# A change to a kernel

A Trainium2 kernel in Tile. Each change is traced through the code before it is run; then its result is given, and at the end why.

## The inputs

From the reference program:

~~~python
D_MODEL = 1024
BATCH = 1
SEQ = 512
DEPTH = 1
DEC_BATCH = 8
DEC_SEQ = 1
PAST_LEN = 4096
PAGE_SIZE = 128
RET_HEADS = 4
RET_DK = 128
RET_DV = 128
GDN_HEADS = 4
GDN_DK = 128
GDN_DV = 128
CONV_W = 4
D_FF = 2816
CHUNK = 64
ROPE_BASE = 10000.0
EPS = 1e-6
RET_QK = RET_HEADS * RET_DK
RET_V = RET_HEADS * RET_DV
GDN_QK = GDN_HEADS * GDN_DK
GDN_V = GDN_HEADS * GDN_DV
CONV_DIM = 2 * GDN_QK + GDN_V
SPLITS = (RET_QK, RET_QK, RET_V, RET_V, CONV_DIM, GDN_V, GDN_HEADS, GDN_HEADS, D_MODEL, D_MODEL)
D_IN = sum(SPLITS)
kernel_name = "hybrid_retention_gdn_macaron_step"
_drawn_inputs = setup_inputs
def setup_inputs(seed: int = 0) -> dict:
    key = jax.random.key(seed)
    ks = iter(jax.random.split(key, 40))
    f32 = jnp.float32
    L = DEPTH
    def nrm(shape, scale):
        return scale * jax.random.normal(next(ks), shape, f32)
    def gain(n):
        return 1.0 + nrm((L, n), 0.02)
    return {
        "x_prompt": nrm((BATCH, SEQ, D_MODEL), 1.0),
        "x_sample": nrm((DEC_BATCH, DEC_SEQ, D_MODEL), 1.0),
        "state_ret": nrm((L, DEC_BATCH, RET_HEADS, RET_DK, RET_DV), 0.1),
        "state_gdn": nrm((L, DEC_BATCH, GDN_HEADS, GDN_DK, GDN_DV), 0.1),
        "state_conv": nrm((L, DEC_BATCH, CONV_W - 1, CONV_DIM), 1.0),
        "ffn1_pre_g": gain(D_MODEL),
        "ffn1_post_g": gain(D_MODEL),
        "ffn1_w_gate": nrm((L, D_MODEL, D_FF), D_MODEL ** -0.5),
        "ffn1_w_up": nrm((L, D_MODEL, D_FF), D_MODEL ** -0.5),
        "ffn1_w_down": nrm((L, D_FF, D_MODEL), D_FF ** -0.5),
        "mix_pre_g": gain(D_MODEL),
        "mix_post_g": gain(D_MODEL),
        "w_in": nrm((L, D_MODEL, D_IN), D_MODEL ** -0.5),
        "ret_norm_g": gain(RET_V),
        "gdn_conv_w": nrm((L, CONV_W, CONV_DIM), CONV_W ** -0.5),
        "gdn_a_log": jnp.log(jax.random.uniform(next(ks), (L, GDN_HEADS), f32, 1.0, 16.0)),
        "gdn_dt_bias": nrm((L, GDN_HEADS), 0.5),
        "gdn_norm_g": gain(GDN_DV),
        "w_ret_branch": nrm((L, RET_V, D_MODEL), RET_V ** -0.5),
        "w_gdn_branch": nrm((L, GDN_V, D_MODEL), GDN_V ** -0.5),
        "w_out": nrm((L, D_MODEL, D_MODEL), D_MODEL ** -0.5),
        "ffn2_pre_g": gain(D_MODEL),
        "ffn2_post_g": gain(D_MODEL),
        "ffn2_w_gate": nrm((L, D_MODEL, D_FF), D_MODEL ** -0.5),
        "ffn2_w_up": nrm((L, D_MODEL, D_FF), D_MODEL ** -0.5),
        "ffn2_w_down": nrm((L, D_FF, D_MODEL), D_FF ** -0.5),
    }
def setup_inputs(seed=0):
    import zlib
    import numpy as np
    out = dict(_drawn_inputs(seed))
    spreads = {}
    factors = {'ffn1_post_g': 3.809,
     'mix_post_g': 10.763,
     'ret_norm_g': 19.582,
     'gdn_norm_g': 25.565,
     'ffn2_pre_g': 17.769,
     'ffn2_post_g': 34.286}
    for name, (base, spread) in spreads.items():
        noise = np.random.default_rng([zlib.crc32(name.encode()), seed]).standard_normal(out[name].shape)
        drawn = base * np.exp(spread * noise) if base else spread * noise
        out[name] = __import__('jax').numpy.asarray(drawn.astype(out[name].dtype))
    for name, factor in factors.items():
        out[name] = (out[name] * factor).astype(out[name].dtype)
    return out
~~~

## The kernel

This version passes the check below. Parts that the changes do not touch are left out, as marked.

~~~python
import numpy as np
import concourse.bass as bass
import concourse.tile as tile
from concourse import mybir
from contextlib import ExitStack
F32 = mybir.dt.float32
F32R = mybir.dt.float32r
AF = mybir.ActivationFunctionType
ALU = mybir.AluOpType
AX = mybir.AxisListType
PSUM = bass.MemoryType.PSUM
DRAM = bass.MemoryType.DRAM
P = 128
D = 1024
KD = D // P
SEQ = 512
DEC = 8
TOK = SEQ + DEC
FF = 2816
KF = FF // P
H = 4
# ... lines 22 to 26 left out
HC = TOK // 2
HALVES = ((0, HC), (HC, HC))
PIECES, PW = 3, -(-HC // 3)
PIECE_AT = [i * (HC - PW) // (PIECES - 1) for i in range(PIECES)]
KH = KD // 2
PAD = CONV_W - 1
TURN = 48
WARM = 9
RAW_BUFS, SPLIT_BUFS, AHEAD = 2, 9, 2
SUM_LAG = 6
SLOTS = 68
# ... lines 38 to 45 stand in the diff
    ("finish_head", 1): {3: 1},
    ("finish_head", 2): {1: 2},
    ("finish_head", 3): {2: -1},
    ("finish_head", 6): {2: 1},
    ("finish_head", 7): {2: -1},
    ("first", 12): {1: 7},
    ("first", 30): {1: 2},
    ("first", 4): {1: 2},
    ("gdn_head", 0): {0: 3, 40: 5},
    ("gdn_head", 1): {0: 3, 51: 1, 52: -3},
    ("gdn_head", 2): {0: 3, 33: 5, 44: -5, 49: 2},
    ("gdn_head", 3): {0: 3},
    ("gdn_head", 4): {0: 3},
# ... lines 59 to 66 stand in the diff
    ("post", 4): {9: 2},
    ("pre_rms", 0): {0: 10},
    ("pre_rms", 1): {0: 3, 1: 4},
    ("pre_rms", 2): {0: -1, 1: 3},
    ("pre_rms", 3): {0: -1, 1: 3},
    ("pre_rms", 4): {0: -1, 1: 3},
    ("pre_rms", 5): {0: -1, 1: 3},
    ("pre_rms", 6): {0: -1, 1: 3},
# ... lines 75 to 83 left out
V_G1PRE, V_G1POST, V_MPRE, V_MPOST, V_G2PRE, V_G2POST = 0, 8, 16, 24, 32, 40
# ... lines 85 to 87 left out
def proj_order():
    order = [(GAB, 0)]
    for group in ((CK, CQ, CV), (RQ, RK, RV), (RG,), (GZ,)):
        order += [(kind, h) for h in range(H) for kind in group]
    for kind in (GR, GG):
        order += [(kind, m) for m in range(KD)]
    return order
# ... lines 95 to 103 stand in the diff
            if d in (0, KD - 1):
                out += rest + [(f"dn{f}", d, 0, 8)]
            else:
                out += rest
                if d % 2 == 0:
                    out += [("down7", f, d - 1, i) for i in range(7)]
        if f == 1:
# ... lines 111 to 118 left out
def stream(first):
    at = []
    for m in range(first, KF):
        for i, (_, _, place) in enumerate(SEVEN):
            if m == KF - 1 and i == 4:
                place = 6.5
            at.append((7 * m + place, m, i))
    return [(m, i) for _, m, i in sorted(at)]
class Both:
    def __init__(self, a, b):
        self.lists, self.n = (a, b), KF - KD
# ... lines 130 to 134 left out
class Kernel:
    def __init__(self, ctx, tc, a):
# ... lines 137 to 141 left out
        self.raw = pool("raw", bufs=RAW_BUFS)
        self.whl = pool("whl", bufs=SPLIT_BUFS)
        self.wk = pool("wk", bufs=2)
        self.sm = pool("small", bufs=8)
        self.ps = pool("ps", bufs=8, space=PSUM)
# ... lines 147 to 150 left out
        for u in self.unit_list:
            if u[0] not in ("seven", "down7"):
                g += 1
                self.group.append(g)
# ... lines 155 to 158 left out
            self.group.append(pairs[u[0:3]])
        self.group.append(g + 1)
        self.first_of = {}
        for j, g in enumerate(self.group):
            self.first_of.setdefault(g, j)
        self.loaded, self.begun = {}, {}
        self.split_done = {}
        self.raw_next = self.split_next = self.use_next = 0
        self.slots_used = 0
# ... lines 168 to 171 left out
        self.ahead = 0
# ... lines 173 to 175 left out
        self.leads = 0
        self.now = 0
    def spawn(self, gen):
        key = gen.__name__
        nth = self.spawned.get(key, 0)
        self.spawned[key] = nth + 1
        later = LATER.get((key, nth), {})
        self.tasks.append([self.now + later.get(0, 0), gen, later, 0])
    def tick(self):
        self.now += 1
        self.add_sums()
        self.prefetch()
        for t in list(self.tasks):
            if t[0] <= self.now:
                try:
                    steps = next(t[1])
                    if steps:
                        t[3] += 1
                        steps += t[2].get(t[3], 0)
                    t[0] = self.now + max(steps, 1)
                except StopIteration:
                    self.tasks.remove(t)
# ... lines 198 to 200 left out
    def name(self, s):
        self.n += 1
        return f"{s}_{self.n}"
    def slot(self, name, shape=(P, TOK), dt=F32):
        return self.big.tile(list(shape), dt, tag="b", name=self.name(name))
    def work(self, tag, n):
        bufs = {"t": 2, "s": 2, "u": 3, "v": 1, "q": 2, "c": 1}.get(tag, 1)
# ... lines 208 to 213 left out
        return self.ps.tile([P, 512], F32, tag="p", name=self.name(name))
    def dbank(self, name, n):
        return self.bank(name)[:, 0:n]
    def load_to(self, j):
        nc, a = self.nc, self.a
        while self.raw_next < min(self.group[min(j, len(self.unit_list))] + RAW_BUFS, self.group[-1]):
            u = self.unit_list[self.first_of[self.raw_next]]
            if u[0] == "seven":
                w, m = a[f"gu{u[1]}"], u[2]
                s1, s3, a22 = self.begun.pop((u[1], m), None) or self.begin_pair(u[1], m)
                t = self.raw.tile([P, KD, P], F32, tag="raw", name=self.name("raw"))
                nc.sync.dma_start(out=t, in_=w[2 * m])
                t = [t[:, 0:KH], s3, None, a22, t[:, KH:KD], s1, None]
            elif u[0] == "down7":
                t = []
                for d in (u[2], u[2] + 1):
                    raw = self.raw.tile([P, KD, P], F32, tag="raw", name=self.name("raw"))
                    nc.sync.dma_start(out=raw, in_=a[f"dn{u[1]}"][d, :, 0:KD, :])
                    t += [raw[:, 0:KH], raw[:, KH:KD]]
            else:
                kind, m, k0, k1 = u
                t = self.raw.tile([P, k1 - k0, P], F32, tag="raw", name=self.name("raw"))
                nc.sync.dma_start(out=t, in_=a[kind][m, :, k0:k1, :])
            self.loaded[self.raw_next] = t
            self.raw_next += 1
# ... lines 239 to 248 left out
    def add_sums(self, upto=-1):
        while self.sums_due and (self.sums_due[0][0] <= self.now and not self.hold_sums or self.sums_due[0][1] <= upto):
            _, _, out, term = self.sums_due.pop(0)
# ... lines 252 to 254 left out
    def prefetch(self, force=False, most=9):
# ... lines 256 to 259 left out
        while self.split_next < min(last, len(self.unit_list)):
# ... lines 261 to 264 left out
            ahead = 8 if seven and self.ahead else self.ahead
# ... lines 266 to 279 left out
    def split(self, j, parts):
        if j not in self.split_done:
            self.load_to(j)
            nk = self.unit_list[j][3] - self.unit_list[j][2]
            self.split_done[j] = tuple(self.whl.tile([P, nk, P], F32R, tag="w", name=self.name("w" + t)) for t in ("hi", "lo"))
            self.started(j)
        t = self.loaded[self.group[j]]
        hi, lo = self.split_done[j]
        for ks in parts:
            self.nc.scalar.copy(hi[:, ks], t[:, ks])
            self.nc.vector.tensor_tensor(lo[:, ks], t[:, ks], hi[:, ks].bitcast(F32), ALU.subtract)
# ... lines 291 to 310 left out
        tt = self.nc.vector.tensor_tensor
# ... lines 312 to 325 left out
    def next_unit(self):
        i = self.use_next
        self.use_next += 1
        self.prefetch()
        while i not in self.split_done:
            self.prefetch(True, 1)
        return self.split_done.pop(i)
    def release(self, n=2):
        self.freed += [self.now] * n
    def passes(self, w, k, xhl, ps, first, last, more=False):
        hi, lo = w
        xh, xl = xhl
        mm = self.nc.tensor.matmul
        mm(ps, hi[:, k, :], xh, start=first, stop=False, skip_group_check=more)
        mm(ps, hi[:, k, :], xl, start=False, stop=False, skip_group_check=more)
        mm(ps, lo[:, k, :], xh, start=False, stop=last, skip_group_check=more)
    def product(self, ws, xs, name, release=1):
        ps = [self.dbank(name, n) for _, n in HALVES]
        steps = [(w, i, k) for w, ks in ws for i, k in enumerate(ks)]
        last = len(steps) - 1
        for s, (w, i, k) in enumerate(steps):
            for hf in range(2):
                while len(xs[hf]) <= k:
                    self.tick()
                self.passes(w, i, xs[hf][k], ps[hf], s == 0, s == last)
            if s == last or steps[s + 1][0] is not w:
                self.release(2 * release)
            self.tick()
        return ps
    def staged(self, jobs, size, xs, name, done, by_k):
        count = 0
        steps = [None] * len(jobs)
        for hf in range(2):
            n = HALVES[hf][1]
            ps = [None] * len(jobs)
            order = [(j, s) for j in range(len(jobs)) for s in range(size)]
            if by_k:
                order = [(j, s) for s in range(size) for j in range(len(jobs))]
            for j, s in order:
                if steps[j] is None:
                    steps[j] = [(w, i, k) for w, ks in jobs[j]() for i, k in enumerate(ks)]
                w, i, k = steps[j][s]
                while len(xs[hf]) <= k:
                    self.tick()
                if ps[j] is None:
                    ps[j] = self.dbank(name, n)
                last = s == size - 1
                self.passes(w, i, xs[hf][k], ps[j], s == 0, last)
                if hf and (last or steps[j][s + 1][0] is not w):
                    self.release()
                count += 1
                if count % 2 == 0:
                    self.tick()
                if last:
                    done(j, hf, ps[j])
    def root(self, ps, n, scale, plus=None):
        m = self.small("ms", [P, n])
        if plus is None:
            self.nc.vector.tensor_scalar(m[0:PW], ps[0:PW, 0:n], scale, EPS, ALU.mult, ALU.add)
        else:
            self.nc.vector.scalar_tensor_tensor(out=m[0:PW], in0=ps[0:PW, 0:n], scalar=scale, in1=plus, op0=ALU.mult, op1=ALU.add)
# ... lines 387 to 389 left out
    def sums(self, ps, acc, n):
        for c in range(n):
            c0 = c // PIECES * HC + PIECE_AT[c % PIECES]
            self.nc.tensor.matmul(ps[0:PW, c : c + 1], acc[:, c0 : c0 + PW], self.ones[:, 0:1], start=True, stop=True)
    def spread(self, r):
        pb = self.bank("rb")
        for c, c0 in enumerate(PIECE_AT):
# ... lines 397 to 399 left out
        return pb[:, 0:HC]
    def rstd(self, acc, scale, wait, plus):
        ps = self.bank("ss")
        self.sums(ps, acc, PIECES)
        _, r = self.root(ps, PIECES, scale, plus)
        yield wait
        return self.spread(r)
# ... lines 407 to 412 stand in the diff
        c0, n = HALVES[hf]
        x = self.x_of(k, hf)
        g = self.vec[:, gcol + k : gcol + k + 1]
        t = self.slot("xhl", (P, 2, n), F32R)
        hi, lo = t[:, 0], t[:, 1]
        nc.scalar.activation(hi, x, AF.Copy, scale=g)
        nc.vector.scalar_tensor_tensor(out=lo, in0=x, scalar=g, in1=hi.bitcast(F32), op0=ALU.mult, op1=ALU.subtract)
        return hi, lo
    def square_sum(self, acc, src, hf, first, eng):
        nc = self.nc
        n = HALVES[hf][1]
        if first:
            nc.scalar.activation(acc, src, AF.Square)
        else:
            sq = self.work("s", n)
            nc.scalar.activation(sq, src, AF.Square)
            eng.tensor_tensor(acc, acc, sq, ALU.add)
    def square(self, k, hf, eng):
        c0, n = HALVES[hf]
        x, out = self.x_of(k, hf), self.sq[k][:, c0 : c0 + n]
        if eng is self.nc.scalar:
            eng.activation(out, x, AF.Square)
        else:
            eng.tensor_tensor(out, x, x, ALU.mult)
    def pre_rms(self, xs, r, plus):
        nc = self.nc
        self.sq = sq = [self.slot("sq") for _ in range(KD)]
        for hf in range(2):
            for k in range(KD):
                while len(xs[hf]) <= k:
                    yield 0
                self.square(k, hf, nc.scalar)
        for k in range(1, KD):
            nc.vector.tensor_tensor(sq[0], sq[0], sq[k], ALU.add)
        while not self.leads:
            yield 0
        yield 4
        yield from self.inverse_rms(sq[0], r, plus)
    def inverse_rms(self, acc, r, plus):
        nc = self.nc
        ps = self.bank("ss")
        self.sums(ps, acc, 2 * PIECES)
        m, s = self.root(ps, 2 * PIECES, 1.0 / D)
        if plus is not None:
            nc.vector.tensor_scalar(plus[0:PW], m[0:PW], EPS, None, ALU.mult)
        self.rooted = True
        self.hold = False
        yield 4
        out = self.wk.tile([P, TOK], F32, tag="rb", name=self.name("rb"), bufs=1)
        for hf, (c0, n) in enumerate(HALVES):
            pb = self.spread(s[:, hf * PIECES : (hf + 1) * PIECES])
            if hf:
                nc.vector.tensor_copy(out[:, c0 : c0 + n], pb)
            else:
                nc.scalar.copy(out[:, c0 : c0 + n], pb)
        for hf, (c0, n) in enumerate(HALVES):
            r[hf] = out[:, c0 : c0 + n]
        self.hold_sums = False
    def post(self, y, acc, hf, gnext, xs, r, plus, plus_next):
        nc = self.nc
        c0, n = HALVES[hf]
        cs = slice(c0, c0 + n)
        self.hold = self.hold_sums = gnext is not None
        yield 1 if gnext is None else 2
        r2 = yield from self.rstd(acc, 1.0 / D, 2 if gnext is None else 3, plus and plus[0:PW, hf * PIECES : (hf + 1) * PIECES])
        if gnext is None:
            r2s = self.work("u", n)
            nc.scalar.copy(r2s, r2)
            ts = []
            for i in range(KD + 1):
# ... lines 483 to 486 left out
                if i:
                    k = i - 1
                    xk = self.x_of(k, hf)
# ... lines 490 to 493 left out
        if not hf:
            self.rooted = False
            self.leads = 0
            self.spawn(self.pre_rms(xs, r, plus_next))
        lag = 2
        for k in range(KD + lag):
            if k < KD:
                t = self.work("t", n)
                nc.vector.tensor_tensor(t, y[k][:, cs], r2, ALU.mult)
                xk = self.x_of(k, hf)
                nc.gpsimd.tensor_tensor(xk, xk, t, ALU.add)
            if k >= lag:
                xs[hf].append(self.split_x(k - lag, hf, gnext))
# ... lines 507 to 511 left out
    def down_pair(self, rest, F, done, load_x):
        nc = self.nc
        tt = nc.vector.tensor_tensor
        banks = [None, None]
        for z in range(2):
            banks += self.product([(self.next_unit(), range(7)), (self.next_unit(), range(7, 14))], rest, "dn")
        a, q, r11, r12, r21, r22 = range(6)
        v = {}
        def add(z, hf, x, y):
            c = self.work("t", HC)
            tt(c, x, y, ALU.add)
            done(z, hf, c)
        for i in range(7):
            self.product7(DOWN7, F, "dn", banks, i)
            if i == 0:
                v["p"] = self.work("u", HC)
                nc.scalar.copy(v["p"], banks[a])
            elif i == 1:
                add(0, 0, v["p"], banks[r11])
            elif i == 3:
                v["u"] = self.work("u", HC)
                nc.scalar.copy(v["u"], banks[a])
                if load_x:
                    load_x()
            elif i == 4:
                v["qs"] = self.work("q", HC)
                nc.scalar.copy(v["qs"], banks[q])
                v["qu"] = self.work("c", HC)
                tt(v["qu"], banks[q], v["u"], ALU.subtract)
                add(1, 0, v["qu"], banks[r21])
            elif i == 5:
                v["v"] = self.work("u", HC)
                nc.scalar.copy(v["v"], banks[a])
                v["qv"] = self.work("v", HC)
                tt(v["qv"], v["qs"], banks[a], ALU.subtract)
                add(1, 1, v["qv"], banks[r22])
            elif i == 6:
                add(0, 1, v["v"], banks[r12])
    def down(self, xin, pieces, gpost, gnext, held, plus=None, plus_next=None, x_from=None, seven=None):
        nc = self.nc
        y = []
        acc = [self.work(f"acc{hf}", HC) for hf in range(2)]
        xs, r = [[], []], [None, None]
        begun = set()
        def evac(d, hf, ps):
            while len(y) <= d:
                y.append(self.slot("y"))
            c0, n = HALVES[hf]
            self.square_sum(acc[hf], ps, hf, hf not in begun, nc.vector)
            begun.add(hf)
            nc.vector.tensor_scalar(y[d][:, c0 : c0 + n], ps, gpost[:, d : d + 1], None, ALU.mult)
            if d == KD - 1:
                self.spawn(self.post(y, acc[hf], hf, gnext, xs, r, plus, plus_next))
        def job():
            ws, k = [], 0
            for cnt in pieces:
                ws.append((self.next_unit(), range(k, k + cnt)))
# ... lines 569 to 575 stand in the diff
        for d in range(0 if seven is None else KD, KD - held):
            if d == 2 and x_from is not None:
                load_x()
            ps = self.product(job(), xin, "dn")
            for hf in range(2):
                evac(d, hf, ps[hf])
        if seven:
# ... lines 583 to 591 left out
        self.staged([job] * held, sum(pieces), xin, "dn", lambda j, hf, ps: evac(KD - held + j, hf, ps), False)
        return xs, r
    def first_units(self, xs, name, groups):
        n = sum(len(g) for g in groups)
        ws, banks = [None] * n, [[None, None] for _ in range(n)]
        early = [self.slot("early") for _ in range(n // 2)]
        for hf, (c0, cols) in enumerate(HALVES):
            for group in groups:
                ps = {}
                for k in range(KD):
                    for j in group:
                        if ws[j] is None:
                            ws[j] = self.next_unit()
                        while len(xs[hf]) <= k:
                            self.tick()
                        if j not in ps:
                            ps[j] = self.dbank(name, cols)
                        self.passes(ws[j], k, xs[hf][k], ps[j], k == 0, k == KD - 1)
                    if len(group) > 1 or k % 2:
                        self.tick()
                for j in group:
                    banks[j][hf] = ps[j]
                    if hf:
                        self.release()
                    else:
                        banks[j][0] = early[j // 2][:, j % 2 * HC : j % 2 * HC + cols]
                        self.nc.scalar.copy(banks[j][0], ps[j])
                if hf:
                    self.leads += 1
        return banks
    def token_factors(self, xs, gcol, F, f):
        nc = self.nc
        while len(xs[1]) < KD or not self.rooted:
            yield 0
        for m in range(PLAIN[f], PLAIN[f] + 2):
            self.begun[f, m] = self.begin_pair(f, m)
        tt, stt = nc.vector.tensor_tensor, nc.vector.scalar_tensor_tensor
        for k in range(KH):
            x11, x12, x21, x22 = (self.x_of(z, hf) for z in (k, k + KH) for hf in range(2))
            g1, g2 = (self.vec[:, gcol + z : gcol + z + 1] for z in (k, k + KH))
            ta, tb = self.slot("ta", (P, 2, HC)), self.slot("tb", (P, 2, HC))
            d = self.slot("xd", (P, 2, HC))
            nc.scalar.activation(d[:, 0], x22, AF.Copy, scale=g2)
            tt(d[:, 1], x11, x12, ALU.subtract)
            stt(out=ta[:, 1], in0=x12, scalar=g1, in1=d[:, 0], op0=ALU.mult, op1=ALU.subtract)
            nc.scalar.activation(ta[:, 0], d[:, 1], AF.Copy, scale=g1)
            stt(out=tb[:, 0], in0=x11, scalar=g1, in1=ta[:, 1], op0=ALU.mult, op1=ALU.subtract)
            stt(out=tb[:, 1], in0=x21, scalar=g2, in1=tb[:, 0], op0=ALU.mult, op1=ALU.subtract)
            yield 1
            for t, names in ((ta, ("T1", "T3")), (tb, ("T2", "T4"))):
                hi, lo = self.slot("th", (P, 2, HC), F32R), self.slot("tl", (P, 2, HC), F32R)
                nc.scalar.copy(hi, t)
                tt(lo, t, hi.bitcast(F32), ALU.subtract)
                for z in range(2):
                    F[names[z]].append((hi[:, z], lo[:, z]))
            F["B11"].append(xs[0][k])
# ... lines 648 to 663 left out
    def ffn(self, plain, xs, r, gpre, gpost, gnext, plus, plus_next, x_from):
        nc = self.nc
        tt = nc.vector.tensor_tensor
# ... lines 667 to 670 left out
        def made(m, h):
            if SPLIT_H[0] <= m < SPLIT_H[1]:
                yield 1
                yield from split_h(h)
            else:
                late[m] = h
        def split_h(h):
            hh = self.slot("hh", (P, TOK), F32R)
            hl = self.slot("hl", (P, TOK), F32R)
            nc.scalar.copy(hh, h)
            yield 1
            tt(hl, h, hh.bitcast(F32), ALU.subtract)
            for hf, (c0, n) in enumerate(HALVES):
                rest[hf].append((hh[:, c0 : c0 + n], hl[:, c0 : c0 + n]))
        def hidden(m, pg, pu):
            h = self.slot("h")
            while r[0] is None or r[1] is None:
                yield 0
            ts = [self.work("t", HC) for _ in range(2)]
            for hf in range(2):
                tt(ts[hf], pg[hf], r[hf], ALU.mult)
            yield 1
            ss = [self.work("s", HC) for _ in range(2)]
            for hf in range(2):
                nc.scalar.activation(ss[hf], ts[hf], AF.Silu)
            yield 1
            for hf, (c0, n) in enumerate(HALVES):
                tt(h[:, c0 : c0 + n], pu[hf], ss[hf], ALU.mult)
            yield from made(m, h)
        def pair(m):
            h = self.slot("h")
            v = {}
            banks = [None] * 3
            def at(i):
                a, b, c = banks
                if i == 0:
                    v["p1"] = self.work("u", HC)
                    nc.scalar.copy(v["p1"], a)
                elif i == 1:
                    v["q"] = self.work("q", HC)
                    nc.scalar.copy(v["q"], c)
                elif i == 2:
                    v["u"] = self.work("u", HC)
                    nc.scalar.copy(v["u"], a)
                elif i == 3:
                    v["c21"] = self.work("c", HC)
                    tt(v["c21"], c, v["u"], ALU.subtract)
                elif i == 4:
# ... lines 719 to 721 left out
                    self.spawn(first(t))
                elif i == 5:
                    v["c22"] = self.work("v", HC)
                    tt(v["c22"], v["q"], a, ALU.subtract)
                else:
                    t = self.work("t", HC)
                    tt(t, a, r[1], ALU.mult)
                    self.spawn(second(t))
# ... lines 730 to 734 left out
                tt(h[:, 0:HC], v["c21"], s, ALU.mult)
            def second(t):
                yield 1
                s = self.work("s", HC)
                nc.scalar.activation(s, t, AF.Silu)
                yield 1
                tt(h[:, HC:TOK], v["c22"], s, ALU.mult)
# ... lines 742 to 753 stand in the diff
                self.spawn(hidden(m, pg, pu))
        while r[0] is None or r[1] is None:
            self.tick()
        pairs = {}
        for n, (m, i) in enumerate(stream(plain)):
            if n == 3:
                self.spawn(hidden(plain - 1, pg, pu))
            if m not in pairs:
                pairs[m] = pair(m)
            banks, at = pairs[m]
            self.product7(SEVEN, F, "sv", banks, i)
            at(i)
        def parts(src, name):
            t = self.slot(name, (P, 2, HC), F32R)
            nc.scalar.copy(t[:, 0], src)
            tt(t[:, 1], src, t[:, 0].bitcast(F32), ALU.subtract)
            return t[:, 0], t[:, 1]
        def down_operands():
            while len(rest[1]) < SPLIT_H[1] - SPLIT_H[0] or len(late) < KF - SPLIT_H[1] + SPLIT_H[0]:
                yield 0
            for m in range(SPLIT_H[1], KF):
                yield from split_h(late[m])
                yield 1
            quarters = []
            for k in range(KD):
                for hf, (c0, n) in enumerate(HALVES):
                    first8[hf].append(parts(late[k][:, c0 : c0 + n], "hp"))
                yield 2
            for k in range(KH):
                D["B11"].append(first8[0][k])
                D["B21"].append(first8[0][k + KH])
                D["B22"].append(first8[1][k + KH])
                x1, x2 = late[k], late[k + KH]
                x11, x12, x21, x22 = x1[:, 0:HC], x1[:, HC:TOK], x2[:, 0:HC], x2[:, HC:TOK]
                ta, tb = self.slot("ta", (P, 2, HC)), self.slot("tb", (P, 2, HC))
                tt(ta[:, 1], x12, x22, ALU.subtract)
                tt(tb[:, 0], ta[:, 1], x11, ALU.subtract)
                tt(tb[:, 1], x21, tb[:, 0], ALU.add)
                tt(ta[:, 0], x11, x12, ALU.subtract)
                yield 1
                for t, names in ((tb, ("N", "T4")), (ta, ("T1", "T3"))):
                    hi, lo = self.slot("th", (P, 2, HC), F32R), self.slot("tl", (P, 2, HC), F32R)
                    nc.scalar.copy(hi, t)
                    tt(lo, t, hi.bitcast(F32), ALU.subtract)
                    for z in range(2):
                        D[names[z]].append((hi[:, z], lo[:, z]))
                    yield 1
        self.spawn(down_operands())
        return self.down(first8, (8, 7, 7), gpost, gnext, 1, plus, plus_next, x_from, (rest, first8, D))
    def run(self):
        nc, a = self.nc, self.a
        c = self.cpool
        warm = c.tile([P, 1], F32, name="warm")
        nc.gpsimd.memset(warm, 0.0)
# ... lines 808 to 814 stand in the diff
        nc.gpsimd.memset(self.mhalf, -0.5)
# ... lines 816 to 824 stand in the diff
        self.gh = c.tile([P, 16], F32, name="gh")
        nc.vector.tensor_scalar(self.gh[:, 0:8], self.vec[:, V_G1POST : V_G1POST + 8], 0.5, None, ALU.mult)
# ... lines 827 to 851 stand in the diff
        xs, r = self.mixer(xs, r, plus2, x1)
        self.spawn(self.keep(x2, xs, r))
        self.ffn(PLAIN[2], xs, r, V_G2PRE, self.gh[:, 8:16], None, plus2, None, x2)
        self.finish()
    def keep(self, out, xs, r):
        x = self.x
        while len(xs[1]) < KD or r[1] is None:
            yield 0
        for hf in range(2):
# ... lines 861 to 876 stand in the diff
    def mixer(self, xs, r, plus_next, x_from):
        nc, a, c = self.nc, self.a, self.cpool
        sl = self.slot
        self.r = r
        self.kcol = c.tile([P, H], F32, name="kcol")
        nc.sync.dma_start(out=self.kcol, in_=a["ret_col"])
        def positions():
            self.cos = sl("cos", (P, TOK))
            self.sin = sl("sin", (P, TOK))
# ... lines 886 to 892 left out
            for hf, (c0, n) in enumerate(HALVES):
# ... lines 894 to 908 left out
        tiles, gate, lead = {}, {}, []
        def project(kind, h):
            if lead:
                ps = lead.pop(0)
            else:
                ps = self.product([(self.next_unit(), range(KD))], xs, "p")
            if (kind, h) == (CK, 1):
                self.spawn(positions())
            if kind == GAB:
                self.spawn(self.gates(self.gate_rows(ps)))
            elif kind in (CQ, CK, CV):
                tiles[kind] = self.conv(ps, kind, h)
                if kind == CV:
                    self.spawn(self.gdn_head(h, tiles[CQ], tiles[CK], tiles[CV]))
                    if h == H - 1:
                        self.spawn(self.decode_gdn())
            elif kind in (RQ, RK):
                tiles[kind] = self.rope(ps, kind, h)
            elif kind == RV:
                v = sl("rv", (P, TOK))
                self.evac_r(v, ps, r)
                nc.gpsimd.tensor_copy(self.rdec[:, 2, h, :], v[:, SEQ:TOK])
                self.spawn(self.ret_head(h, tiles[RQ], tiles[RK], v))
                if h == H - 1:
                    self.spawn(self.decode_ret())
            elif kind in (RG, GZ):
                s = sl("sg", (P, TOK))
                self.evac_r(s, ps, r)
                self.spawn(self.finish_head(kind, h, s))
            else:
                t = sl("gate", (P, TOK))
                self.evac_r(t, ps, r)
                gate[kind, h] = t
                def tanh():
                    yield 2
                    nc.scalar.activation(t, t, AF.Tanh, scale=0.5)
                self.spawn(tanh())
        lead += self.first_units(xs, "p", ((0, 1), (2, 3)))
        while r[0] is None or r[1] is None:
            self.tick()
# ... lines 949 to 951 left out
        done = set()
# ... lines 953 to 959 left out
        for out, g in ((RG, GR), (GZ, GG)):
            for m in range(0, KD, 2):
# ... lines 962 to 966 left out
                hi, lo = self.next_unit()
                for z in range(2):
                    ks = slice(z * H, (z + 1) * H)
# ... lines 970 to 986 left out
        for hf, (c0, n) in enumerate(HALVES):
# ... lines 988 to 992 left out
        for hf, (c0, n) in enumerate(HALVES):
# ... lines 994 to 1005 left out
        for hf, (c0, n) in enumerate(HALVES):
# ... lines 1007 to 1029 left out
        nc.scalar.activation(gb, gb, AF.Exp, scale=-1.0)
# ... lines 1031 to 1093 left out
    def conv(self, ps, kind, h):
# ... lines 1095 to 1098 left out
        for hf, (c0, n) in enumerate(HALVES):
# ... lines 1100 to 1104 left out
        acc = self.slot("cv", (P, SEQ))
# ... lines 1106 to 1119 left out
        for hf, (c0, n) in enumerate(HALVES):
# ... lines 1121 to 1140 left out
        nc.scalar.activation(kd, self.transposed(k), AF.Copy, scale=self.kcol[:, h : h + 1])
# ... lines 1142 to 1159 left out
        ps = self.bank("pu")
# ... lines 1161 to 1216 left out
        tt = nc.vector.tensor_tensor
# ... lines 1218 to 1303 left out
    def inverse(self, AT, out, eng):
# ... lines 1305 to 1320 left out
        T, tmp, TTc, Tc = (pack[:, i, :] for i in range(4))
        T, tmp = (t.rearrange("p (q i) -> p q i", i=32) for t in (T, tmp))
# ... lines 1323 to 1384 left out
    def finish_head(self, kind, h, sg):
# ... lines 1386 to 1397 left out
        hi = self.slot("oh", (P, TOK), F32R)
        lo = self.slot("ol", (P, TOK), F32R)
# ... lines 1400 to 1405 left out
        for hf, (c0, n) in enumerate(HALVES):
            self.ohl[kind, h, hf] = (hi[:, c0 : c0 + n], lo[:, c0 : c0 + n])
    def column_sums(self, src, n):
        ps = self.bank("cs")
# ... lines 1410 to 1413 left out
        ps = self.bank("cs")
# ... lines 1415 to 1455 left out
    def state_products(self, src, rhs, n):
        nc = self.nc
        acc = self.cpool.tile([P, 32 * n], F32, name=self.name("sp"))
# ... lines 1459 to 1469 left out
    def decode_ret(self):
        nc, c = self.nc, self.cpool
        q, k, v = (self.rdec[:, i] for i in range(3))
        ks = c.tile([P, H, DEC], F32, name="rks")
# ... lines 1474 to 1477 left out
        acc = self.prod
# ... lines 1479 to 1487 left out
        sq = self.small("rsq", [P, 32])
# ... lines 1489 to 1498 left out
        yield from self.state_update(rows, ks, self.a["sret"], decay, self.a["srets"])
    def decode_gdn(self):
# ... lines 1501 to 1505 left out
        acc, tmp = both[:, 0], both[:, 1]
        w = self.vec[:, V_CONV : V_CONV + 48].rearrange("p (t j) -> p t j", j=CONV_W)
        tt = nc.vector.tensor_tensor
        for j in range(CONV_W):
            wj = w[:, :, j : j + 1].to_broadcast([P, 12, DEC])
            tt(tmp if j else acc, self.cdec[:, :, j, :], wj, ALU.mult)
            if j:
                tt(acc, acc, tmp, ALU.add)
        nc.scalar.activation(acc, acc, AF.Silu)
        q, k, v = (acc[:, 4 * i : 4 * i + 4, :] for i in range(3))
        sq = self.small("gsq", [P, 64])
        tt(sq, acc[:, 0:8, :], acc[:, 0:8, :], ALU.mult)
        yield 6
        rs = self.const("gdr", [P, 64])
        yield from self.rsqrt(sq, 64, 1.0, "gdm", rs)
# ... lines 1521 to 1528 left out
        yield from self.state_products(self.a["sgdn"], lambda h, b: kq[:, h, b, :], 2)
# ... lines 1530 to 1532 left out
        u = c.tile([P, H, DEC], F32, name="gu")
        tt(u, pm2[:, :, :, 0], eg, ALU.mult)
        tt(u, v, u, ALU.subtract)
# ... lines 1536 to 1541 left out
        sq = self.small("gosq", [P, H, DEC])
        tt(sq, o, o, ALU.mult)
        yield 4
        rs = self.const("gor", [P, 32])
        yield from self.rsqrt(sq.rearrange("p h b -> p (h b)"), 32, 1.0 / P, "gom", rs)
# ... lines 1547 to 1550 left out
        def decay(s, h, b0):
            for b in range(4):
                nc.scalar.activation(s[:, b, :], s[:, b, :], AF.Copy, scale=eg[:, h, b0 + b : b0 + b + 1])
        yield from self.state_update(rows, kn, self.a["sgdn"], decay, self.a["sgdns"])
    def finish_decode(self, kind):
        nc = self.nc
        on = self.on_dec_r if kind == RG else self.on_dec_g
        fs = []
        for h in range(H):
            hi, lo, g = self.oparts[kind, h]
            fs.append(self.small("df", [P, DEC]))
            nc.vector.scalar_tensor_tensor(out=fs[h], in0=on[:, h, :], scalar=g, in1=self.sgd[kind, h], op0=ALU.mult, op1=ALU.mult)
        for h in range(H):
            nc.scalar.copy(self.oparts[kind, h][0][:, SEQ:TOK], fs[h])
        yield 1
        for h in range(H):
            hi, lo, g = self.oparts[kind, h]
            nc.vector.tensor_tensor(lo[:, SEQ:TOK], fs[h], hi[:, SEQ:TOK].bitcast(F32), ALU.subtract)
def layouts(i):
    f = np.float32
# ... lines 1571 to 1582 stand in the diff
    blocks = []
    for kind, h in proj_order():
        if kind == GAB:
            b = np.zeros((D, P), f)
            b[:, 0:8] = w[:, 4096:4104]
        else:
            b = w[:, start[kind] + h * P : start[kind] + (h + 1) * P]
        blocks.append(b.reshape(KD, P, P).transpose(1, 0, 2))
    out["win"] = asc(np.stack(blocks))
    br = np.stack([col_tiles(i["w_ret_branch"][0]), col_tiles(i["w_gdn_branch"][0])])
    out["wbr"] = asc(br.reshape(KD, 2, P, H, P).transpose(0, 2, 1, 3, 4).reshape(KD, P, 2 * H, P))
    out["wo"] = asc(col_tiles(i["w_out"][0]))
    cols = lambda v: v.reshape(-1, P).T
    rep = lambda v: np.broadcast_to(v.reshape(1, -1), (P, v.size))
    out["vec"] = asc(
        np.concatenate(
            [cols(i[n][0]) for n in ("ffn1_pre_g", "ffn1_post_g", "mix_pre_g", "mix_post_g", "ffn2_pre_g", "ffn2_post_g")]
            + [cols(i["ret_norm_g"][0]), cols(i["gdn_norm_g"][0])]
            + [i["gdn_conv_w"][0].reshape(CONV_W, 12, P).transpose(2, 1, 0).reshape(P, 48)]
# ... lines 1602 to 1605 left out
    assert out["vec"].shape == (P, V_COLS)
    out["sret"] = asc(i["state_ret"][0].transpose(2, 1, 0, 3))
    out["sgdn"] = asc(i["state_gdn"][0].transpose(2, 1, 0, 3))
    out["sconv"] = asc(i["state_conv"][0].reshape(DEC, PAD, 12, P).transpose(3, 2, 1, 0))
    j, c = np.arange(P)[:, None], np.arange(P)[None, :]
    out["cst"] = asc(np.stack([np.eye(P), j <= c, np.where(j <= c, 0.0, -1e30)], 1).astype(f))
    gam = 1.0 - 2.0 ** (-5.0 - np.arange(H))
    d = np.where(j <= c, gam[:, None, None] ** np.maximum(c - j, 0)[None], 0.0) * DK_SCALE
    out["ret_d"] = asc(d.transpose(1, 0, 2).astype(f))
    out["ret_row"] = asc(np.broadcast_to((gam[:, None] ** (np.arange(P) + 1)[None])[None], (P, H, P)).astype(f))
    out["ret_col"] = asc((gam[None, :] ** (P - 1 - np.arange(P))[:, None] * DK_SCALE).astype(f))
    pos = np.concatenate([np.arange(SEQ), np.full(DEC, PAST)]).astype(f)
    inv = np.power(f(10000.0), -np.arange(0, P, 2, dtype=f) / f(P))
    ang = (pos[:, None] * inv[None, :]).T
    cos, sin = np.cos(ang), np.sin(ang)
    out["rope"] = asc(np.stack([np.concatenate([cos, cos]), np.concatenate([-sin, sin])], 1).astype(f))
    g = np.arange(P)[:, None, None] % 8
    out["eye4"] = asc((np.arange(32)[None, None, :] == g + 8 * np.arange(4)[None, :, None]).astype(f))
# ... lines 1624 to 1633 left out
def kernel(**inputs):
    import concourse.bacc as bacc
    from concourse.bass_utils import run_bass_kernel_spmd
# ... lines 1637 to 1648 left out
    y = o["yT"].transpose(1, 3, 2, 0).reshape(TOK, D)
# ... lines 1650 to 1659 left out
~~~

## The check

Each version is built for the chip and then run in the instruction-level simulator with its race detector on. The run must end, and the outputs must be finite and agree with the reference within bounds. A version can fail by a data race, a semaphore race, a deadlock, NaN or inf, wrong values, a read of memory that it has not written, or a refusal by the build. The simulator fills memory that was never written with NaN and refuses most reads of bytes that still belong to an earlier tile. Tile gives a tile its slot at its first write; tiles of one tag take their slots in the order in which the code first writes them, while other ready work may be reordered; a deadlock over slots is found when the kernel is built.

## Change 1, to the kernel above

~~~diff
--- before.py
+++ after.py
@@ -38,8 +38,8 @@
 RET_WAIT = 5
 PLAIN = {1: 3, 2: 4}
 SPLIT_H = (8, 21)
+LEAD = 3
 LATER = {
-    ("begin", 0): {1: 1},
     ("decode_gdn", 0): {1: 8, 2: 2, 10: 3},
     ("down_operands", 0): {9: -3},
     ("down_operands", 1): {5: -1},
@@ -59,8 +59,7 @@
     ("gdn_head", 5): {0: 3},
     ("gdn_head", 6): {0: 3},
     ("gdn_head", 7): {0: 3},
-    ("leads", 0): {1: 2},
-    ("leads", 1): {0: 3},
+    ("leads", 0): {0: 3},
     ("post", 0): {1: 2, 2: -1},
     ("post", 1): {0: 3, 1: -3, 3: -3, 9: 2},
     ("post", 3): {0: 5, 1: -7, 2: 1},
@@ -95,9 +94,7 @@
 def units():
     out = []
     for f in (1, 2):
-        for m in range(KF):
-            if m < PLAIN[f]:
-                out += [(f"gu{f}", 2 * m, 0, 8), (f"gu{f}", 2 * m + 1, 0, 8)]
+        out += [(f"gu{f}", j, 0, 8) for j in range(LEAD if f == 1 else 0, 2 * PLAIN[f])]
         out += [("seven", f, m, i) for m, i in stream(PLAIN[f])]
         for d in range(KD):
             rest = [(f"dn{f}", d, 8, 15), (f"dn{f}", d, 15, 22)]
@@ -407,6 +404,8 @@
     def x_tiles(self):
         return [[self.slot("x", (P, 2, HC)) for _ in range(KH)] for _ in range(2)]
     def x_of(self, k, hf):
+        if self.x_whole is not None:
+            return self.x_whole[k][:, hf * HC : (hf + 1) * HC]
         return self.x[hf][k // 2][:, k % 2]
     def split_x(self, k, hf, gcol):
         nc = self.nc
@@ -569,7 +568,7 @@
                 k += cnt
             return ws
         def load_x():
-            self.x = self.x_tiles()
+            self.x, self.x_whole = self.x_tiles(), None
             for hf in range(2):
                 for k in range(0, KD, 2):
                     nc.sync.dma_start(out=self.x[hf][k // 2], in_=x_from[:, hf, k : k + 2])
@@ -742,12 +741,24 @@
                 yield from made(m, h)
             return banks, at
         self.spawn(self.token_factors(xs, gpre, F, 1 if x_from is self.a["xT"] else 2))
-        lead = self.first_units(xs, "g", ((0,), (1,)) if x_from is self.a["xT"] else ((0, 1), (2, 3)))
-        def leads():
-            for j in range(0, len(lead), 2):
-                yield from hidden(j // 2, *lead[j : j + 2])
-        self.spawn(leads())
-        for m in range(len(lead) // 2, plain):
+        if x_from is self.a["xT"]:
+            lead = self.front(xs, r)
+            self.spawn(hidden(0, *lead[0:2]))
+            half = [None, None]
+            def up(j, hf, ps):
+                half[hf] = ps
+                if hf:
+                    self.spawn(hidden(1, lead[2], half))
+            self.staged([lambda: [(self.next_unit(), range(KD))]], KD, xs, "u", up, False)
+            done = 2
+        else:
+            lead = self.first_units(xs, "g", ((0, 1), (2, 3)))
+            def leads():
+                for j in range(0, len(lead), 2):
+                    yield from hidden(j // 2, *lead[j : j + 2])
+            self.spawn(leads())
+            done = 2
+        for m in range(done, plain):
             pg = self.product([(self.next_unit(), range(KD))], xs, "g")
             pu = self.product([(self.next_unit(), range(KD))], xs, "u")
             if m < plain - 1:
@@ -808,7 +819,6 @@
         nc.scalar.activation(warm, warm, AF.Silu)
         self.vec = c.tile([P, V_COLS], F32, name="vec")
         nc.sync.dma_start(out=self.vec, in_=a["vec"])
-        self.x = self.x_tiles()
         self.ones = c.tile([P, P], F32, name="ones")
         nc.gpsimd.memset(self.ones, 1.0)
         self.mhalf = c.tile([P, 1], F32, name="mhalf")
@@ -816,9 +826,13 @@
         ps = self.bank("warm")
         for i in range(WARM):
             nc.tensor.matmul(ps[:, 0:P], self.ones, self.ones, start=True, stop=True)
-        self.load_first()
-        for k in range(0, KD, 2):
-            nc.sync.dma_start(out=self.x[1][k // 2], in_=a["xT"][:, 1, k : k + 2])
+        self.x, self.x_whole, self.lead_w = None, [], []
+        for k in range(KD):
+            self.lead_w.append(self.slot("leadw", (P, LEAD * P)))
+            nc.sync.dma_start(out=self.lead_w[k], in_=a["lead"][:, k])
+            self.x_whole.append(self.slot("x"))
+            nc.sync.dma_start(out=self.x_whole[k], in_=a["xk"][:, k])
+        self.load_to(0)
         self.cst = c.tile([P, 3, P], F32, name="cst")
         nc.sync.dma_start(out=self.cst, in_=a["cst"])
         self.ident, self.triu, self.negm = (self.cst[:, i, :] for i in range(3))
@@ -827,25 +841,7 @@
         nc.vector.tensor_scalar(self.gh[:, 8:16], self.vec[:, V_G2POST : V_G2POST + 8], 0.5, None, ALU.mult)
         plus1, plus2 = self.const("plus1", [P, 2 * PIECES]), self.const("plus2", [P, 2 * PIECES])
         xs, r = [[], []], [None, None]
-        for k in range(0, KD, 2):
-            self.split(0, [slice(k, k + 2)])
-            xs[0] += [self.split_x(k + z, 0, V_G1PRE) for z in range(2)]
-        self.split(1, [slice(k, k + 2) for k in range(0, KD, 2)])
-        xs[1] += [self.split_x(k, 1, V_G1PRE) for k in range(KD)]
-        self.split(2, [slice(0, KD)])
-        self.sq = [self.slot("sq") for _ in range(KD)]
-        for hf, (sq_eng, add_eng) in enumerate(((nc.gpsimd, nc.gpsimd), (nc.scalar, nc.vector))):
-            c0, n = HALVES[hf]
-            acc = self.sq[0][:, c0 : c0 + n]
-            for k in range(KD):
-                self.square(k, hf, sq_eng)
-                if k:
-                    add_eng.tensor_tensor(acc, acc, self.sq[k][:, c0 : c0 + n], ALU.add)
-        self.ahead = AHEAD
-        def begin():
-            yield 14
-            yield from self.inverse_rms(self.sq[0], r, plus1)
-        self.spawn(begin())
+        self.front_plus = plus1
         xs, r = self.ffn(PLAIN[1], xs, r, V_G1PRE, self.gh[:, 0:8], V_MPRE, plus1, None, a["xT"])
         x1, x2 = (self.dram.tile([P, 2, KD, HC], F32, name=n) for n in ("x1", "x2"))
         self.spawn(self.keep(x1, xs, r))
@@ -861,16 +857,51 @@
             for k in range(0, KD, 2):
                 self.nc.sync.dma_start(out=out[:, hf, k : k + 2], in_=x[hf][k // 2])
                 yield 1
-    def load_first(self):
-        nc, a = self.nc, self.a
-        t = self.raw.tile([P, KD, P], F32, tag="raw", name=self.name("raw"))
-        self.loaded[0] = t
-        self.raw_next = 1
-        for k in range(0, KD, 2):
-            ks = slice(k, k + 2)
-            nc.sync.dma_start(out=t[:, ks], in_=a["gu1"][0, :, ks, :])
-            nc.sync.dma_start(out=self.x[0][k // 2], in_=a["xT"][:, 0, k : k + 2])
-        self.load_to(0)
+    def front(self, xs, r):
+        nc = self.nc
+        tt, stt = nc.vector.tensor_tensor, nc.vector.scalar_tensor_tensor
+        acc = None
+        banks = [[self.dbank("g", HC) for _ in range(2)] for _ in range(LEAD)]
+        ws = []
+        def operands(k):
+            x, raw = self.x_whole[k], self.lead_w[k]
+            g = self.vec[:, V_G1PRE + k : V_G1PRE + k + 1]
+            w = self.whl.tile([P, 2, LEAD * P], F32R, tag="w", name=self.name("wl"))
+            hi, lo = self.slot("xh", (P, TOK), F32R), self.slot("xl", (P, TOK), F32R)
+            nc.scalar.copy(w[:, 0], raw)
+            nc.scalar.activation(hi, x, AF.Copy, scale=g)
+            tt(w[:, 1], raw, w[:, 0].bitcast(F32), ALU.subtract)
+            stt(out=lo, in0=x, scalar=g, in1=hi.bitcast(F32), op0=ALU.mult, op1=ALU.subtract)
+            for hf, (c0, n) in enumerate(HALVES):
+                xs[hf].append((hi[:, c0 : c0 + n], lo[:, c0 : c0 + n]))
+            ws.append(tuple(w[:, z].rearrange("p (u m) -> p u m", m=P) for z in range(2)))
+        def squares(k):
+            nonlocal acc
+            sq = self.slot("sq")
+            nc.scalar.activation(sq, self.x_whole[k], AF.Square)
+            if acc is None:
+                acc = sq
+            else:
+                tt(acc, acc, sq, ALU.add)
+        for k in range(KD):
+            operands(k)
+            if k:
+                squares(k - 1)
+        squares(KD - 1)
+        self.slots_used += KD
+        self.ahead = AHEAD
+        def begin():
+            yield 2
+            yield from self.inverse_rms(acc, r, self.front_plus)
+        for k in range(KD):
+            for j in range(LEAD):
+                for hf in range(2):
+                    self.passes(ws[k], j, xs[hf][k], banks[j][hf], k == 0, k == KD - 1)
+                self.tick()
+            self.release(1)
+            if k == KD - 2:
+                self.spawn(begin())
+        return banks
     def evac_r(self, out, ps, r, off=0):
         for hf, (c0, n) in enumerate(HALVES):
             self.nc.vector.tensor_tensor(out[:, off + c0 : off + c0 + n], ps[hf], r[hf], ALU.mult)
@@ -1571,12 +1602,15 @@
     asc = np.ascontiguousarray
     out = {}
     x = np.concatenate([i["x_prompt"][0], i["x_sample"][:, 0]], 0)
+    out["xk"] = asc(x.T.reshape(KD, P, TOK).transpose(1, 0, 2))
     out["xT"] = asc(x.T.reshape(KD, P, 2, HC).transpose(1, 2, 0, 3))
     def col_tiles(w):
         return w.reshape(w.shape[0] // P, P, w.shape[1] // P, P).transpose(2, 1, 0, 3)
     for n in (1, 2):
         g, u = col_tiles(i[f"ffn{n}_w_gate"][0]), col_tiles(i[f"ffn{n}_w_up"][0])
         out[f"gu{n}"] = asc(np.stack([g, u], 1).reshape(2 * KF, P, KD, P))
+        if n == 1:
+            out["lead"] = asc(out["gu1"][0:LEAD].transpose(1, 2, 0, 3).reshape(P, KD, LEAD * P))
         out[f"dn{n}"] = asc(col_tiles(i[f"ffn{n}_w_down"][0]))
     w = i["w_in"][0]
     start = {RQ: 0, RK: 512, RV: 1024, RG: 1536, CQ: 2048, CK: 2560, CV: 3072, GZ: 3584, GAB: 4096, GR: 4104, GG: 5128}
~~~

### Trace

1. The diff, in order.
 - `LEAD = 3`; `("begin", 0)` is dropped from `LATER`; `leads` keys renumbered. Task timing only.
 - `units()`: ffn1 starts at `gu1` unit 3; ffn2 unchanged.
 - `x_of` gains a branch on `x_whole`; `load_x` clears it.
 - `ffn`: ffn1 takes `front`, then a one-job `staged`; PSUM tag "p".
 - `run`: `x_tiles()` goes; 8 `leadw` and 8 `x` slots (tag "b") are loaded from `lead` and `xk`; `load_to(0)`.
 - The old splits, squares and `begin` leave `run`; `front_plus` is set.
 - `load_first` becomes `front`: tag "w" tiles, `xh`/`xl`/`sq` slots, six banks.
 - `layouts`: new `xk` and `lead`.

2. Does the unit list still match its consumers? For f=1, `range(3, 6)` gives units 3, 4, 5: up of pair 1, then gate and up of pair 2. `front` covers 0, 1, 2: gate 0, up 0, gate 1. `staged` calls `next_unit()` once, because `steps[0]` is kept over both halves, and takes unit 3. The loop `range(2, 3)` takes 4 and 5. `pg, pu` belong to m=2 and `hidden(plain - 1, pg, pu)` spawns at n=3. For f=2, `range(0, 8)`: `first_units` takes four, m=2 and m=3 take four. The counts agree.

3. Are the new inputs laid out as read? `gu1[0:3]` is (3,128,8,128); transpose(1,2,0,3) gives (128,8,3,128), reshaped to (128,8,384). `a["lead"][:, k]` is [128,384], as is the `leadw` slot. `x.T.reshape(8,128,520).transpose(1,0,2)` gives [128,8,520]; `xk[:, k]` is [128,520]. The view `(u m)` with m=128 gives u=3, so `hi[:, j, :]` is unit j's block for contraction tile k. The lines that bind `layouts` entries into `a` are left out.

4. Who writes each byte before its first read? `vec`, `leadw` and `x` are DMA'd in `run` before `front`. `operands(k)` writes `w[:, 0]` on ScalarE, `w[:, 1]` on VectorE, `xh` on ScalarE over 520 columns, and `xl` on VectorE. Passes at k read `w` and both 260-column halves, all written. `acc` is the first `sq`, squared whole, and seven adds follow; `begin` reads it after `squares(7)`. These are tracked tiles, so Tile places the waits. The Trainium skill's warning that the Vector drain does not make a same-engine read-after-write safe is met by those generated semaphores, not by queue order.

5. Operand legality. All new elementwise inputs lie in SBUF from partition 0, so the inputs share a quadrant. `hidden` now reads `pg[hf]` and `pu[hf]` from PSUM for both halves; each `tt` has one PSUM input, with `r[hf]` or `ss[hf]` in SBUF. The PSUM page says a second PSUM input would read as zeros; none arises. Each bank holds 260 fp32 = 1040 B of 2048.

6. Can the interleaved accumulation clear itself? In `front`, k=0 starts six groups, one per bank; k=7 stops them. Per the Trainium skill's PSUM page, `first_mm` clears bits over its own 2 KiB bank. `dbank` returns a separate padded bank per tile, so no group clears another. Closed.

7. Do eight banks suffice? First-write order: warm, six "g", `ss`, then "u" half 0, two `rb`, "u" half 1. `begin` spawns after k=6; the first tick of k=7 runs `yield 2`, the third writes `ss`. Six g + `ss` + u0 (warm's bank) = 8. `root` reads `ss` and frees it. Four ticks later, at count 8 of `staged`, `rb0` takes that bank; ScalarE copies it out; `rb1` follows; VectorE copies that. Neither copy needs a later matmul. `r` is then set, and `hidden(0)`, later in the task list, reads `lead[0]` in that tick. `u1` finds a free bank. Next: lead[2] (2), u0 and u1 (2), m=2's four = 8, with `lead[1]` freed by `hidden(0)` during the eight ticks of each product. `hidden(1)` frees four before the stream. No cycle.

8. Weight slots. Tag "w" has 9 buffers; the new tile is 2*384*4 = 3072 B against 4096. Eight are first written before any pass, needing no release. `slots_used += 8` and `release(1)` eight times balance. Unit 3's pair takes the ninth slot and `wl0`'s; the latter frees after k=0's last pass, already earlier on TensorE. The gating lines in `prefetch` are left out, but `next_unit` forces only after all eight passes are issued. Closed.

9. Does tag "b" overflow? Slots are 2080 B; `leadw` needs 1536. In `front`, without what `prefetch` loads: 8 leadw + 8 x + 16 xh/xl + at most 8 sq = 40 of 68. The early `x_whole` life ends with `token_factors`. One longer life appears: `xh` and `xl` join both halves, so a tile needed for one half stays whole. Earlier, four `xhl` tiles of half 1 could go if only `xs[1][4:]` is used later (lines left out), so the stream may hold 16 instead of 12.

10. Late stream peak for ffn1: 16 x operands + 16 th/tl = 32. `late` 0..7 is 8; hh/hl for m=8..19 is 24; h20 with its hh/hl is 3; total 67, and h21 makes 68. At h21's write, products of pair 21 have already begun releasing operands, and they do not read h21. Whether `begin_pair` keeps its `s1`, `s3`, `a22` in this tag is in left-out lines; if so, up to three more live then. Even so, h20 goes once split and `a22`'s readers are earlier splits. The printed lines show no cycle, though the margin is thin.

11. Does anyone read the old `self.x` too early? Until `load_x`, `x_of` uses `x_whole[k][:, hf*260:(hf+1)*260]`, right for `token_factors`. `load_x` runs inside ffn1's down phase, before `post` and before `keep` starts and binds `x = self.x`. `post` therefore updates the reloaded tiles, as `keep` expects. `self.sq` is set afresh by `pre_rms`.

12. Hooks that went with the removed code. `inverse_rms` still sets `rooted`, which frees `token_factors`; `leads` is consulted only in `pre_rms`, after `post` zeroes it and ffn2 or the mixer raises it through `first_units`. `ahead` is set before the first tick of `front`. Closed.

13. Weighing: arithmetic keeps the same three-pass split and the same sum of squares, so values should agree. The riskiest new access is `rb1` and u1 with eight banks taken, closed by the copies in `inverse_rms` and by `hidden(0)` reading `lead[0]`. The residual risk is slot pressure in tag "b". The forecast is a pass.

Verdict before the run: it passes the check (chance of passing: 77 in 100).

### Result

The version passed the check. It also gave the right result on a Trainium2 chip.

## Why change 1 passed

A near version deadlocked:

~~~text
DeadlockException: Deadlock detected!
Tile rb_98_497 (needed by I-498, InstMatmult from kernel.py::396) is waiting for a slot of tag 'p' of pool 'ps' (bufs=8); all of that tag's slots are held by g_22_142, g_23_143, g_24_144, g_25_145, g_26_146, g_27_147, u_75_401, u_89_460.
If the tiles on a line above must be live at the same time, raise bufs= for their tag or give some of them another tag.
  line 1680, in kernel: with tile.TileContext(nc) as tc, ExitStack() as ctx:
~~~

From that version to this one:

~~~diff
--- before.py
+++ after.py
@@ -41,5 +41,4 @@
 LEAD = 3
 LATER = {
-    ("begin", 0): {1: 1},
     ("decode_gdn", 0): {1: 8, 2: 2, 10: 3},
     ("down_operands", 0): {9: -3},
@@ -61,6 +60,5 @@
     ("gdn_head", 6): {0: 3},
     ("gdn_head", 7): {0: 3},
-    ("leads", 0): {1: 2},
-    ("leads", 1): {0: 3},
+    ("leads", 0): {0: 3},
     ("post", 0): {1: 2, 2: -1},
     ("post", 1): {0: 3, 1: -3, 3: -3, 9: 2},
@@ -894,5 +892,5 @@
         self.ahead = AHEAD
         def begin():
-            yield 4
+            yield 2
             yield from self.inverse_rms(acc, r, self.front_plus)
         for k in range(KD):
~~~

The kernel could most easily have broken over the eight slots of PSUM tag "p". Six "g" banks stay held until `hidden` has `r`, and `r` is set only after `inverse_rms` writes two "rb" banks. `spread` must therefore get a bank before both "u" banks are first written.

The timing follows from `tick` and `spawn`. `begin` is spawned before the three ticks of k=7. It first runs at tick 1, and `yield 2` brings "ss" at tick 3. The inner `yield 4` brings both "rb" at tick 7. `staged` ticks once per two counts, so tick 7 is count 8. The second "u" is first written at count 9. Six g, one u and one rb make eight; the copies free each rb, and `hidden(0)` then reads `lead[0]`.

In the near version, `yield 4` plus `("begin", 0): {1: 1}` makes 5. "ss" comes at tick 6 and "rb" at tick 10, which is count 14, after count 9. The message names exactly these holders: six g, `u_75_401`, `u_89_460`, with `rb_98_497` waiting. The cycle is that rb needs a bank, the g banks need `r`, and `r` needs rb.

The rule, from "The check", is that first writes of a tag keep code order. No tick is spare: a total of 3 would put rb at count 10, after count 9 (not run).

The trace in hindsight. Step 7 decided it: its order "`ss`, then "u" half 0, two `rb`, "u" half 1" and its "count 8 of `staged`" both recount correctly, and the near version's message confirms the hazard there. It did not say that count 9 is the limit.

One clause of step 7 is false: `lead[1]` is not freed "during the eight ticks of each product". `hidden(0)` reads `lead[0]` at tick 7 and `lead[1]` at tick 9, which is count 12 of `staged`, before m=2's products begin; the conclusion of the step stands. 

Steps 8, 9 and 10 rested on left-out lines: the `prefetch` gating, which operands `token_factors` keeps, and where `begin_pair` allocates. Step 11 also rests partly on the left-out lines that call `down_pair`. The build's success settles the slot doubts of 8 to 10 for this version, and the right chip result settles the values.

To carry over. When a tick-scheduled task must get a PSUM bank before a producer takes the last one, convert its yields, including any `LATER` extra, into ticks and compare them with the loop count at which the competing bank is first written.
